# A change to a kernel

A Trainium2 kernel in raw Bass. Each change is traced through the code before it is run; then its result is given, and at the end why.

## The inputs

From the reference program:

~~~python
D_MODEL = 1024
BATCH = 1
SEQ = 256
DEPTH = 1
N_HEADS_A = 8
HEAD_DIM = 64
WIDTH_A = N_HEADS_A * HEAD_DIM
IDX_HEADS = 8
IDX_DIM = 64
TOPK_MAX = 256
N_HEADS_B = 8
WIDTH_B = N_HEADS_B * HEAD_DIM
N_BUCKETS = 32
MAX_DISTANCE = 128
PEER_HEADS = 8
N_KEYS = 128
N_EXPERTS = N_KEYS * N_KEYS
PEER_QDIM = 256
PEER_HALF = PEER_QDIM // 2
PEER_TOPK = 16
Q_BLOCK = 128
TOK_CHUNK = 128
EPS = 1e-6
IN_SPLIT_SIZES = (WIDTH_A, WIDTH_A, WIDTH_A,
                  IDX_HEADS * IDX_DIM, IDX_DIM, IDX_HEADS,
                  WIDTH_B, WIDTH_B, WIDTH_B,
                  D_MODEL, D_MODEL)
IN_WIDTH = 3 * WIDTH_A + IDX_HEADS * IDX_DIM + IDX_DIM + IDX_HEADS + 3 * WIDTH_B + 2 * D_MODEL
MEM_LEN = 256
CONV_CH = D_MODEL // 4
MOBA_WIDTH = D_MODEL // 2
N_MOBA_HEADS = MOBA_WIDTH // HEAD_DIM
GLA_WIDTH = D_MODEL // 4
N_GLA_HEADS = 4
GLA_DV = GLA_WIDTH // N_GLA_HEADS
GLA_DK = GLA_DV // 2
GLA_KEY_WIDTH = N_GLA_HEADS * GLA_DK
GLA_GATE_RANK = 16
GLA_CHUNK = 64
def setup_inputs(seed=0):
    out = dict(first_inputs(seed))
    for name, value in second_inputs(seed + 1).items():
        if name != "x":
            out[name + "_2"] = value
    return out
def setup_inputs(seed=0):
    import zlib
    import numpy as np
    out = dict(_drawn_inputs(seed))
    spreads = {}
    factors = {'b_ada': 3.869,
     'norm1_g': 3.13,
     'norm2_g': 2.907,
     'sc_conv_b_2': 6.102,
     'gla_b_gate_2': 8.0,
     'gla_norm_g_2': 4.015,
     'norm_xattn_g_2': 8.0,
     'norm_mem_g_2': 7.302,
     'ffn_conv_b_2': 23.552,
     'norm_ffn_g_2': 8.0}
    for name, (base, spread) in spreads.items():
        noise = np.random.default_rng([zlib.crc32(name.encode()), seed]).standard_normal(out[name].shape)
        drawn = base * np.exp(spread * noise) if base else spread * noise
        out[name] = __import__('jax').numpy.asarray(drawn.astype(out[name].dtype))
    for name, factor in factors.items():
        out[name] = (out[name] * factor).astype(out[name].dtype)
    return out
~~~

## The kernel

This version passes the check below. Parts that the changes do not touch are left out, as marked.

~~~python
import math
from contextlib import ExitStack
import numpy as np
import concourse.bass as bass
from concourse import mybir
from concourse.alu_op_type import AluOpType as ALU
ACT = mybir.ActivationFunctionType
F32 = mybir.dt.float32
U32 = mybir.dt.uint32
F32R = mybir.dt.float32r
AX = mybir.AxisListType.X
T = 256
NC = 2048
UNIT = 1024
# ... lines 15 to 18 left out
class Queues:
# ... lines 20 to 27 left out
    def do(self, eng, fn, *after, inc=True, apart=False):
        if eng != "tensor" and not apart:
            after = after + ((eng, self.sems[eng], self.count[eng]),)
        self.items[eng].append((after, fn, self.sems[eng] if inc else None, 1))
# ... lines 32 to 34 left out
    def load(self, eng, out, in_, *after):
        self.nload += 1
        sem = self.ctx.enter_context(self.nc.semaphore(f"dma{self.nload}"))
        return self.dma(eng, out, in_, sem, 1, *after)
    def dma(self, eng, out, in_, sem, nth, *after):
        e = self.engine(eng)
        self.items[eng].append((after, lambda: e.dma_start(out, in_), sem, 16))
# ... lines 42 to 47 left out
        for after, fn, sem, by in self.items[eng]:
# ... lines 49 to 58 left out
def build(nc, A, out, scratch):
    with ExitStack() as ctx:
        q = Queues(nc, ctx)
        V, S, G, TE = nc.vector, nc.scalar, nc.gpsimd, nc.tensor
        def sb(name, shape, dt=F32, where=ctx):
            return where.enter_context(nc.sbuf_tensor(name, shape, dt))
# ... lines 65 to 67 left out
        H = sb("H", [128, 2, 8, T], F32R)
        cst = sb("cst", [128, 768])
        vecs = sb("vecs", [128, A["vecs"].shape[1]])
        mod = sb("mod", [128, 48])
        sm = sb("sm", [128, 160])
        cond = sb("cond", [128, 8])
        rT = sb("rT", [128, 5, T])
        banks = [ctx.enter_context(nc.psum_tensor(f"bank{i}", [128, 512], F32)) for i in range(8)]
        bank_free = [None] * 8
        bank_at = [0]
        held = set()
        def take():
            assert len(held) < 8
            while bank_at[0] % 8 in held:
                bank_at[0] += 1
            i = bank_at[0] % 8
            bank_at[0] += 1
            held.add(i)
            return i
        def free(b, mark):
            bank_free[b] = mark
            held.discard(b)
        def room(n=1):
            return 8 - len(held) >= n + 2
        ident = cst[:, 0:128]
        ones = cst[:, 128:256]
# ... lines 94 to 97 left out
        def dve(fn, *after, **k):
            return q.do("vector", fn, *after, **k)
        def act(fn, *after, **k):
            return q.do("scalar", fn, *after, **k)
        def pool(fn, *after, **k):
            return q.do("gpsimd", fn, *after, **k)
        def pe(fn, *after, **k):
            return q.do("tensor", fn, *after, **k)
        def mm(o, l, r, start, stop, *after, inc=False):
            return pe(lambda: TE.matmul(o, l, r, start=start, stop=stop, skip_group_check=True), *after, inc=inc)
        def mm3(o, l, r, start, stop, *after, inc=False):
            mm(o, l[0], r[0], start, False, *after)
            mm(o, l[0], r[1], False, False)
            return mm(o, l[1], r[0], False, stop, inc=inc)
        jobs = []
        def spawn(gen):
            jobs.append(gen)
        def pump(conc=3):
            for g in list(jobs[:conc]):
                if next(g, "end") == "end":
                    jobs.remove(g)
# ... lines 119 to 123 left out
        def add_slots(name, aps):
            sets[name] = list(range(len(slot_ap), len(slot_ap) + len(aps)))
            for ap in aps:
                slot_sem.append(ctx.enter_context(nc.semaphore(f"slot{len(slot_ap)}")))
                slot_ap.append(ap)
                slot_uses.append(0)
                slot_free.append(())
# ... lines 131 to 134 left out
        queue, loaded, ready, turn = [], [], [], {}
# ... lines 136 to 138 left out
        part = {}
# ... lines 140 to 149 left out
        def plan(name, n, where, kind="split", width=UNIT):
# ... lines 151 to 154 left out
        def fetch():
            if len(loaded) == limit[0]:
                return False
            name, j, width, where, kind = queue[len(loaded)]
# ... lines 159 to 172 left out
        def prepare():
            name, j, width, where, kind = queue[len(ready)]
# ... lines 175 to 179 left out
            hi, lo = bufs[b]
            mh = act(lambda: S.copy(hi[:, 0:width], raw), m, free_at, apart=True)
            if share[0] and len(ready) % share[0] == 0:
                ml = pool(lambda: G.tensor_tensor(lo[:, 0:width], raw, hi[:, 0:width].bitcast(F32), ALU.subtract),
                          mh, free_at, apart=True)
            else:
                ml = dve(lambda: V.tensor_tensor(lo[:, 0:width], raw, hi[:, 0:width].bitcast(F32), ALU.subtract),
                         mh, free_at, apart=True)
            slot_free[s] = (ml,)
            ready.append(((hi, lo), ml, b))
        taken = [0]
        def unit(name, conc=3):
            while name != "w_ada" and queue[taken[0]][0] == "w_ada":
                ada_step()
            n = taken[0]
            taken[0] += 1
            assert queue[n][0] == name, (queue[n], name)
            while fetch():
                pass
            while len(ready) < min(len(loaded), n + ahead[0]) and (buf_free or queue[len(ready)][4] == "raw"):
                prepare()
            assert len(ready) > n
            pump(conc)
            data, m, s = ready[n]
            def done(mark):
                if queue[n][4] == "raw":
                    slot_free[s] = (mark,)
                elif s not in closed:
                    buf_free.append((s, mark))
            return data, m, done
        l_vecs = q.load("scalar", vecs[:, :], A["vecs"])
        l_cst = q.load("scalar", cst[:, :], A["cst"])
        l_x = q.load("scalar", xT[:, :, :], A["xT"])
        VO = A["voff"]
        def vec(name, j, n=1):
            o = VO[name] + j
            return vecs[:, o:o + n]
        def tri3(ap, n):
            return ap.rearrange("p (a b) -> p a b", a=n)
        def flat(ap):
# ... lines 220 to 245 stand in the diff
            m = dve(lambda: V.tensor_scalar(t, t, -0.5, 1.5, ALU.mult, ALU.add), m)
            return dve(lambda: V.tensor_tensor(r, r, t, ALU.mult), m)
        t_free = [None] * 3
        def sumsq():
            st = {"b": take(), "k": 0}
            def add(src, m):
                k = st["k"]
                st["k"] += 1
                t = rT[:, 2 + k % 2, :]
                m = act(lambda: S.activation(t, src, ACT.Square), m, t_free[k % 2], apart=True)
                t_free[k % 2] = st["last"] = mm(banks[st["b"]][:, 0:T], ones, t, k == 0, k == 7, m, l_cst,
                                                    bank_free[st["b"]], inc=True)
            st["add"] = add
            return st
        def norm(src, st, gain, m_free=(), shift=None, m_shift=(), dst=None, keep=None):
# ... lines 261 to 263 left out
            a = dve(lambda: V.tensor_scalar(ms, banks[b][:, 0:T], 1.0 / 1024, EPS, ALU.mult, ALU.add), st["last"], *m_free)
# ... lines 265 to 273 left out
            def scale(j):
# ... lines 275 to 279 left out
            for j in range(8):
                t, hi, lo = rT[:, 2 + j % 3, :], dst[:, 0, j, :], dst[:, 1, j, :]
# ... lines 282 to 295 left out
        def cut(hi, lo, src, *after):
            m = act(lambda: S.copy(hi, src), *after)
            return dve(lambda: V.tensor_tensor(lo, src, hi.bitcast(F32), ALU.subtract), m)
        def lin(name, ncols, rhs, m_rhs, evac, kt=8, conc=3, c0=0):
            at = {"left": 0}
            for p in range(c0 // 2, ncols // 2):
                b = None
                for j in range(2):
                    for k in range(kt):
                        if at["left"] == 0:
                            w, lw, done = unit(name, conc)
                            at.update(w=w, lw=lw, done=done, left=8)
                        if b is None:
                            b = take()
                        o = (8 - at["left"]) * 128
                        at["left"] -= 1
                        wh, wl = at["w"]
                        last = mm3(banks[b][:, j * T:(j + 1) * T], (wh[:, o:o + 128], wl[:, o:o + 128]), rhs(k),
                                   k == 0, k == kt - 1, at["lw"], m_rhs(k), bank_free[b],
                                   inc=(k == kt - 1 or at["left"] == 0))
                        if at["left"] == 0:
                            at["done"](last)
                evac(p, b, last)
        def lin_nat(name, lhs, m_lhs, width, evac):
            b2 = None
            kk = UNIT // width
            for c in range(8 // kk):
                w, lw, done = unit(name)
# ... lines 324 to 337 left out
        hk, hkt = of(H), of_t(H)
# ... lines 339 to 350 left out
        def attend(heads, qT, kT, vN, Y, y0, marks, bm, m_bm, W_of, st_all, scale, sc, m_free, ydone):
# ... lines 352 to 354 left out
            def item(pair, t, par):
# ... lines 356 to 360 left out
                W = 128 * nk
# ... lines 362 to 409 left out
                yb, fr, _ = state["y"][pair]
# ... lines 411 to 418 left out
                if state["y"][pair][2] == 4:
                    state["live"] = 0
                    for i in range(2):
                        j = 2 * pair + i
                        m = cut(Y[:, 0, y0 + j, :], Y[:, 1, y0 + j, :], banks[yb[i]][:, 0:T], last)
# ... lines 424 to 426 left out
            def run():
                lanes = []
                left = list(items)
                while left or lanes:
                    if len(lanes) < 3 and left:
                        if not lanes or lanes[-1][1] > 0:
                            lanes.append([item(*left.pop(0)), 0])
                    for ln in list(lanes):
                        ln[1] += 1
                        if next(ln[0], "end") == "end":
                            lanes.remove(ln)
                    yield
            return run()
        def parted(w, where, kind="split", width=UNIT):
# ... lines 441 to 447 stand in the diff
                plan("w_ada", 1, "far", "raw")
        parted([("w_pa", 4), ("w_o", 8)], "far")
        parted([("w_pq", 16), ("u", 128)], "four")
        plan("v", 2, "near")
        plan("v", 126, "four")
# ... lines 453 to 466 stand in the diff
        Ya = sb("Ya", [128, 2, 4, T], F32R, where=ph)
        off = [0]
        base = [PA]
        def scr(n):
            a = off[0]
            off[0] += n
            assert off[0] <= base[0].shape[1], off[0]
            return base[0][:, a:a + n]
# ... lines 475 to 502 stand in the diff
        reps, stores, l_bm, bias_end = [], [], [], []
        rbs = flat(sg)
        def bias_job():
            for h in range(8):
                o = 512 + 128 * h
                reps.append(dve(lambda h=h, o=o: V.tensor_copy(ohs[:, o:o + 128], ohs[:, 384 + h:385 + h].broadcast_to((32, 128))),
                                l_rb))
            for h in range(8):
                o = 512 + 128 * h
                b = take()
                rb = rbs[:, 384 * h:384 * h + 384]
                m = mm(banks[b][:, 0:384], ohs[:, o:o + 128], ohs[:, 0:384], True, True, reps[h], l_oh, bank_free[b], inc=True)
                w = dve(lambda b=b, rb=rb: V.tensor_copy(rb, banks[b][:, 0:384]), m)
                free(b, w)
                stores.append(q.load("gpsimd", scratch[h], rb, w))
                yield
            bias_end.append(m)
            for h in range(8):
                fl = scratch[h].rearrange("p n -> (p n)")
                src = fl[127:127 + 128 * 383].rearrange("(p n) -> p n", n=383)
                l_bm.append(q.load("gpsimd", bm[:, h, 128:384], src[:, 0:256], stores[h]))
        spawn(bias_job())
        qi_m = []
        lin("w_qi", 4, hk, mh, copy_to(flat(qiT), qi_m))
        w, lw, done = unit("w_ki")
        b = take()
        for k in range(8):
            last = mm3(banks[b][:, 0:T], (w[0][:, k * 128:(k + 1) * 128], w[1][:, k * 128:(k + 1) * 128]), hk(k),
                       k == 0, k == 7, lw, bank_free[b], inc=(k == 7))
# ... lines 532 to 544 stand in the diff
            m_rel_free = None
            for t in range(2):
                W = 128 * (t + 1)
                rel = relb.rearrange("p (a b) -> p a b", a=8)[:, :, 0:W]
                for par in range(2):
                    for g in range(2):
                        while not room(1):
                            yield
                        b = take()
                        hs = [par + 4 * g, par + 4 * g + 2]
                        rows = slice(64 * par, 64 * par + 64)
                        for i, h in enumerate(hs):
                            last = mm(banks[b][:, i * 256:i * 256 + W], qiT[rows, h // 2, t * 128:(t + 1) * 128],
                                      kiT[rows, 0:W], True, True, qi_m[-1], m_ki, bank_free[b], inc=(i == 1))
                        mr = act(lambda b=b, h=hs[0], rel=rel, W=W: S.activation(
                            rel[:, h:h + 3:2, :], tri3(banks[b][:, :], 2)[:, :, 0:W], ACT.Relu), last, m_rel_free)
                        free(b, mr)
                yield
                acc = wk[:, 0:W]
                m = dve(lambda rel=rel, acc=acc, t=t: V.tensor_scalar(acc, rel[:, 0, :], sm[:, 48 + 8 * t:49 + 8 * t], None, ALU.mult),
                        mr, m_wi)
                for h in range(1, 8):
                    m = dve(lambda rel=rel, acc=acc, t=t, h=h: V.scalar_tensor_tensor(
# ... lines 568 to 570 left out
                m = pool(lambda acc=acc, W=W, t=t: G.affine_select(out=acc, in_=acc, compare_op=ALU.is_ge, fill=LOW, base=128 * t,
                                                                  pattern=[[-1, W]], channel_multiplier=1), m)
                yield
                for r in range(8):
                    m = dve(lambda acc=acc: V.max(sm[:, 64:72], acc), m)
                    m = dve(lambda acc=acc: V.match_replace(acc, sm[:, 64:72], acc, GONE), m)
# ... lines 577 to 580 left out
                m = dve(lambda acc=acc, md=md: V.tensor_scalar(md, acc, -3.2e38, NEG, ALU.is_gt, ALU.mult), m)
                m_madd = pool(lambda md=md, W=W, t=t: G.affine_select(out=md, in_=md, compare_op=ALU.is_ge, fill=NEG, base=128 * t,
                                                                     pattern=[[-1, W]], channel_multiplier=1), m)
            m0 = pool(lambda: G.tensor_tensor(bm[:, :, 0:128], bm[:, :, 256:384],
                                              madd[:, 0:128].rearrange("p (a b) -> p a b", a=1).broadcast_to((128, 8, 128)), ALU.add),
                      m_madd, *l_bm)
            m_bm.append(pool(lambda: G.tensor_tensor(bm[:, :, 128:384], bm[:, :, 128:384],
                                                     madd[:, 128:384].rearrange("p (a b) -> p a b", a=1).broadcast_to((128, 8, 256)),
                                                     ALU.add), m0))
        spawn(index_job())
        qa_m, ka_m, va_m, qb_m, kb_m, vb_m = [], [], [], [], [], []
        lin("w_qb", 4, hk, mh, copy_to(qbT, qb_m))
        lin("w_kb", 4, hk, mh, copy_to(kbT, kb_m))
# ... lines 594 to 609 stand in the diff
                bs = [take() for _ in range(4)]
                ms = [None] * 4
                for i, b in enumerate(bs):
                    h = 4 * wave + i
                    r = slice(64 * (h % 2), 64 * (h % 2) + 64)
                    mm(banks[b][:, 0:256], kb3[r, h // 2, 0:128], qb3[r, h // 2, :], True, True,
                       qb_m[-1], kb_m[-1], bank_free[b])
                    last = mm(banks[b][:, 256:384], kb3[r, h // 2, 128:256], qb3[r, h // 2, 128:256], True, True, inc=True)
                    ms[i] = act(lambda b=b, i=i: S.activation(zs[i][0], banks[b][:, 0:384], ACT.Abs, scale=0.125),
                                last, *done_z[i], apart=True)
                yield
                mins = [dve(lambda b=b, i=i: V.tensor_scalar(zs[i][1], banks[b][:, 0:384], 0.125, 0.0, ALU.mult, ALU.min),
                            ms[i], *done_z[i], apart=True) for i, b in enumerate(bs)]
                ms = [act(lambda i=i: S.activation(zs[i][0], zs[i][0], ACT.Exp, scale=-1.0), ms[i], apart=True) for i in range(4)]
                yield
                ms = [act(lambda i=i: S.activation(zs[i][0], zs[i][0], ACT.Ln, bias=1.0), ms[i], apart=True) for i in range(4)]
# ... lines 626 to 631 stand in the diff
                    free(b, ms[i])
                    ms[i] = pool(lambda i=i: G.tensor_tensor(diagonals(zs[i][2]), diagonals(zs[i][2]), up2, ALU.mult), ms[i], l_cst,
                                 apart=True)
                yield
                yield
                for i in range(4):
                    while not room(1):
                        yield
                    b = take()
                    z2 = zs[i][2]
                    mm(banks[b][:, 0:256], tri_gt, z2[:, 0:256], True, False, ms[i], bank_free[b])
                    mm(banks[b][:, 128:256], ones, z2[:, 256:384], False, True)
                    last = mm(banks[b][:, 256:384], tri_gt, z2[:, 256:384], False, True, inc=True)
                    ms[i] = dve(lambda b=b, i=i: V.tensor_tensor(zs[i][1], zs[i][1], banks[b][:, 0:384], ALU.add), last)
# ... lines 646 to 648 left out
                for i in range(4):
                    m = act(lambda i=i: S.activation(zs[i][1], zs[i][1], ACT.Exp), ms[i], apart=True)
                    ms[i] = pool(lambda i=i: G.tensor_tensor(diagonals(zs[i][1]), diagonals(zs[i][1]), up2, ALU.mult), m, apart=True)
                yield
                yield
                for p in range(2):
                    while not room(1):
                        yield
                    yb = take()
                    fr = bank_free[yb]
                    for i in (2 * p, 2 * p + 1):
                        h = 4 * wave + i
                        z1 = zs[i][1]
                        o = banks[yb][64 * (h % 2):64 * (h % 2) + 64, :]
                        mm(o[:, 0:256], vb3[:, 0, 64 * h:64 * h + 64], z1[:, 0:256], True, False, ms[i], vb_m[-1], fr)
                        last = mm(o[:, 128:256], vb3[:, 1, 64 * h:64 * h + 64], z1[:, 256:384], False, True, inc=True)
                        done_z[i] = (last,)
                    j = 2 * wave + p
                    m = cut(Yb[:, 0, j, :], Yb[:, 1, j, :], banks[yb][:, 0:256], last)
# ... lines 668 to 674 stand in the diff
        lin_nat("w_va", hkt, mh, 512, nat_to(va, 512, va_m))
        def bm_a(h, t, W):
            a = 0 if t == 0 else 128
# ... lines 678 to 687 stand in the diff
            d = flat(sg[:, 2 * c:2 * c + 2, :])
            sg_m.append(act(lambda: S.activation(d, banks[b][:, :], ACT.Sigmoid), m, *stores))
            free(b, sg_m[-1])
        lin("w_g", 16, hk, mh, gate)
        M = H
        m_mg = [None] * 8
        def merge_b(c, b, m):
            g = flat(sg[:, 8 + 2 * c:8 + 2 * c + 2, :])
            n = dve(lambda: V.tensor_tensor(g, banks[b][:, :], g, ALU.mult), m, sg_m[-1])
            free(b, n)
        def merge_a(c, b, m):
            g = flat(sg[:, 2 * c:2 * c + 2, :])
            gb = flat(sg[:, 8 + 2 * c:8 + 2 * c + 2, :])
            n = dve(lambda: V.tensor_tensor(g, banks[b][:, :], g, ALU.mult), m)
            free(b, n)
            n = dve(lambda: V.tensor_tensor(g, g, gb, ALU.add), n)
            n = cut(flat(M[:, 0, 2 * c:2 * c + 2, :]), flat(M[:, 1, 2 * c:2 * c + 2, :]), g, n)
# ... lines 705 to 712 stand in the diff
                for j in range(2):
                    i = 2 * c + j
                    if col is None:
                        n = dve(lambda i=i, j=j: V.tensor_tensor(xT[:, i, :], banks[b][:, j * T:(j + 1) * T], xT[:, i, :], ALU.add), m)
                    else:
                        n = dve(lambda i=i, j=j: V.scalar_tensor_tensor(out=xT[:, i, :], in0=banks[b][:, j * T:(j + 1) * T],
                                                                        scalar=mod[:, col + i:col + i + 1], in1=xT[:, i, :],
                                                                        op0=ALU.mult, op1=ALU.add), m)
                    marks[i] = n
                free(b, n)
                m_x.append(n)
                def later():
                    yield
                    for i in (2 * c, 2 * c + 1):
                        sums["add"](xT[:, i, :], marks[i])
                spawn(later())
# ... lines 729 to 731 left out
        lin("w_o", 8, of(M), lambda k: m_mg[k], resid(16, sums))
        drain()
        ph.close()
        ph = ExitStack()
# ... lines 736 to 759 left out
        def peer_q(c, b, m):
# ... lines 761 to 763 left out
            def later():
                yield
                b = take()
                for t in range(2):
                    for j in range(2):
                        last = mm(banks[b][:, (2 * t + j) * 128:(2 * t + j + 1) * 128],
                                  z[:, j * T + t * 128:j * T + (t + 1) * 128],
                                  skt[:, (2 * c + j) * 128:(2 * c + j + 1) * 128], True, True, e, l_sk, bank_free[b], inc=True)
                qh_free[c % 3] = last
                x = act(lambda: S.copy(SC[:, :, 2 * c:2 * c + 2, :], banks[b][:, :].rearrange("p (t j n) -> p t j n", t=2, j=2)), last)
                free(b, x)
                m_s[c] = x
# ... lines 776 to 874 left out
        def tables(g):
            z, fr = tb[g % 3], tb_free[g % 3]
# ... lines 877 to 916 left out
        def coef(i):
            hi, lo = cf[i % 8]
# ... lines 919 to 923 left out
        for i in range(128):
            w, lw, done = unit("v")
            if i + 4 < 128:
                coef(i + 4)
            hi, lo = cf[i % 8]
# ... lines 929 to 935 left out
        m_pv = last
        ph.close()
        ph = ExitStack()
# ... lines 939 to 961 left out
        for d in range(4):
            b = take()
            for j in range(2):
                for t in range(2):
                    c = 2 * d + j
                    src = fn[:, t * 1024 + c * 128:t * 1024 + (c + 1) * 128]
                    last = pe(lambda b=b, j=j, t=t, src=src: TE.transpose(
                        banks[b][:, j * T + t * 128:j * T + (t + 1) * 128], src, ident), *m_f, bank_free[b])
            ev(d, b, last)
        memT = tri3(scr(2048), 8)
        bmm = tri3(scr(3072), 8)
        l_mem = q.load("scalar", memT, A["memT"], m_pv)
        l_bmm = q.load("scalar", bmm, A["bmm"], m_pv)
        mqT, mkT, mv = scr(1024), scr(1024), scr(1024)
        ccT = scr(512)
        uT = scr(2 * 258)
        ctmp = scr(512)
        gqk = scr(512)
        goT = scr(512)
        gv = scr(512)
        lrT = scr(256)
# ... lines 983 to 989 stand in the diff
            mem_s["add"](memT[:, j, :], l_mem)
        hm = norm(memT, mem_s, lambda j: vec("norm_mem_g", j), dst=Ym)
        x3 = norm(xT, sums, lambda j: vec("final_g", j), keep=xT)
        x_m = []
        lin("w2_xk", 2, of(Ym), lambda k: hm[k], copy_to(xkT, x_m))
        lin_nat("w2_xv", of_t(Ym), lambda k: hm[k], 256, nat_to(xv, 256, x_m))
        sums = sumsq()
        for j in range(8):
# ... lines 998 to 1004 stand in the diff
        z_m = []
        lin("w2_mq", 4, hk, mh3, copy_to(mqT, z_m))
        lin("w2_mk", 4, hk, mh3, copy_to(mkT, z_m))
        lin_nat("w2_mv", hkt, mh3, 512, nat_to(mv, 512, z_m))
        m_mo = z_m[-1]
        def bm_m(h, t, W):
            a = 0 if t == 0 else 128
            return bmm[:, h:h + 3:2, a:a + W]
        mb_done = {}
        spawn(attend(8, tri3(mqT, 4), tri3(mkT, 4), tri3(mv, 2), Ym, 2, lambda: [m_mo],
                     bm_m, lambda: [l_bmm], lambda t: t + 1, sm[:, 80:104], 0.125, sc_b, (m_mo,), mb_done))
        g_m = []
# ... lines 1017 to 1027 stand in the diff
            n = act(lambda: S.activation(goT, banks[b][:, :], ACT.Silu), m)
            free(b, n)
            g_m.append(n)
        lin("w2_go", 2, hk, mh3, go)
        m_go = g_m[-1]
        gla_m = []
        sc_g = sb("sc_g", [128, 1792], where=ph2)
        def gla_job():
# ... lines 1036 to 1038 left out
            while not room(1):
                yield
            b = take()
            for t in range(2):
                o_ = banks[b][:, t * 128:(t + 1) * 128]
                mm(o_, lrT[0:16, t * 128:(t + 1) * 128], gt[0:16, 1280:1408], True, False, m_lr, l_g, bank_free[b])
                last = mm(o_, ones[0:1, :], gt[0:1, 1408:1536], False, True, l_gb, inc=True)
            zg = banks[b][:, 0:256]
            mab = m = act(lambda: S.activation(la, zg, ACT.Abs), last)
            m = act(lambda: S.activation(la, la, ACT.Exp, scale=-1.0), m)
            m = act(lambda: S.activation(la, la, ACT.Ln, bias=1.0), m)
# ... lines 1050 to 1066 left out
            for c in range(4):
                act(lambda c=c: S.activation(kend[:, c * 64:(c + 1) * 64], bT[:, c * 64:(c + 1) * 64], ACT.Exp, scale=-1.0,
                                             bias=bT[:, c * 64 + 63:c * 64 + 64]), m)
# ... lines 1070 to 1184 left out
        m_x.clear()
        sums = sumsq()
        lin("w2_o", 8, of(Ym), m_cat, resid(None, sums))
        drain()
        h4 = norm(xT, sums, lambda j: vec("norm_xattn_g", j), dst=H)
        xqT = ctmp
        x_q = []
        lin("w2_xq", 2, hk, lambda k: h4[k], copy_to(xqT, x_q))
        xo_done = {}
        spawn(attend(4, tri3(xqT, 2), tri3(xkT, 2), tri3(xv, 2), Ym, 0, lambda: [x_q[-1], x_m[-1]],
                     None, lambda: [], lambda t: 2, sm[:, 80:104], 0.125, sc_b, (m_x[-1],), xo_done))
        drain()
        m_x.clear()
        sums = sumsq()
        lin("w2_xo", 8, of(Ym), lambda k: xo_done[k], resid(None, sums), kt=2)
        drain()
        x_end = m_x[-1]
        ph2.close()
        act_t = sb("act_t", [128, 2, 22, T], F32R, where=ph)
        split4 = sb("split4", [128, 4, 2, UNIT], F32R, where=ph)
# ... lines 1205 to 1236 stand in the diff
        done_ = []
        for j in range(8):
            done_.append(q.load("sync", out[:, j, :], xT[:, j, :], h6[j]))
        assert taken[0] == len(queue) == len(ready)
        block = ctx.enter_context(nc.Block())
        @block.sync
        def _(e):
            q.emit("sync", e)
# ... lines 1245 to 1258 left out
        ph.close()
# ... lines 1260 to 1264 left out
def constants():
# ... lines 1266 to 1281 left out
    for h in range(8):
        slope = f(2.0 ** -(h + 1))
        for t in range(2):
            q_, k_ = 128 * t + p[:, None], np.arange(128 * (t + 1))[None, :]
            v = np.where(q_ >= k_, -(slope * (q_ - k_).astype(f)), NEG)
            bmm[:, h, (0 if t == 0 else 128):(128 if t == 0 else 384)] = v
    return cst, oh, gc, bmm
def tiles(w, kt, per):
    K, N = w.shape
    a = w.reshape(kt, 128, N // 128, 128).transpose(2, 1, 0, 3).reshape(N // 128 // per, per, 128, kt * 128)
    return np.ascontiguousarray(a.transpose(0, 2, 1, 3).reshape(N // 128 // per, 128, per * kt * 128))
def rows(w, width):
    kk = NC // width
    a = w.reshape(8 // kk, kk, 128, width).transpose(0, 2, 1, 3)
    return np.ascontiguousarray(a.reshape(8 // kk, 128, NC))
def cols(v):
    v = v.reshape(-1)
    return v.reshape(-1, 128).T
def lay_out(i):
    f = {k: np.asarray(v) for k, v in i.items()}
    A = {}
    w = f["w_in"][0]
    o = np.cumsum([0, 512, 512, 512, 512, 64, 8, 512, 512, 512, 1024, 1024])
    part = [w[:, o[n]:o[n + 1]] for n in range(11)]
# ... lines 1306 to 1312 stand in the diff
    A["w_pa"], A["w_pb"] = tiles(f["w_proj_a"][0], 4, 4), tiles(f["w_proj_b"][0], 4, 4)
    A["w_o"] = tiles(f["w_out"][0], 8, 2)
    A["w_pq"] = tiles(f["peer_wq"][0], 8, 2)
    A["sub_keys"] = np.ascontiguousarray(f["peer_sub_keys"][0].reshape(16, 128, 128).transpose(2, 0, 1).reshape(128, 2048))
    A["u"] = np.ascontiguousarray(
        f["peer_u"][0].reshape(64, 2, 128, 8, 128).transpose(0, 4, 1, 3, 2).reshape(64, 128, 2048))
    A["v"] = np.ascontiguousarray(f["peer_v"][0].reshape(64, 2, 128, 1024).transpose(0, 2, 1, 3).reshape(64, 128, 2048))
    w = f["w_in_2"][0]
    o = np.cumsum([0, 256, 256, 256, 512, 512, 512, 128, 128, 256, 256, 16])
    p2 = [w[:, o[n]:o[n + 1]] for n in range(11)]
    A["w2_cb"], A["w2_cc"], A["w2_ch"] = (tiles(p2[n], 8, 2) for n in range(3))
# ... lines 1324 to 1336 stand in the diff
    A["w_up"] = tiles(ag(f["ffn_w_up_2"][0]), 8, 2)
    dn = pad(f["ffn_w_down_2"][0].T, 2816).T
    A["w_dn"] = np.ascontiguousarray(
        dn.reshape(22, 128, 8, 128).transpose(2, 0, 1, 3).reshape(22, 8, 128, 128).transpose(0, 2, 1, 3).reshape(22, 128, 1024))
    A["xT"] = np.ascontiguousarray(f["x"][0].T.reshape(8, 128, 256).transpose(1, 0, 2))
    A["memT"] = np.ascontiguousarray(f["mem_2"][0].T.reshape(8, 128, 256).transpose(1, 0, 2))
    A["rel_bias"] = f["rel_bias"]
    A["w_gate"] = f["gla_w_gate_2"][0]
    A["b_gate"] = f["gla_b_gate_2"]
    parts = [("c", cols(f["c"])), ("b_ada", cols(f["b_ada"])), ("norm1_g", cols(f["norm1_g"])),
# ... lines 1347 to 1350 left out
             ("gla_norm_g", np.concatenate([f["gla_norm_g_2"], f["gla_norm_g_2"]], 1).T),
             ("f_w", cols(ag(f["ffn_conv_w_2"][0]))), ("f_b", cols(ag(f["ffn_conv_b_2"])))]
    voff, n = {}, 0
    for name, a in parts:
        voff[name] = n
        n += a.shape[1]
    A["vecs"] = np.ascontiguousarray(np.concatenate([a for _, a in parts], 1))
    A["cst"], A["oh"], A["gcst"], A["bmm"] = constants()
    return A, voff
def kernel(**inputs):
# ... lines 1361 to 1364 left out
    A, feeds = {}, {}
    for name, a in arrays.items():
        A[name] = nc.dram_tensor(f"in_{name}", a.shape, mybir.dt.from_np(a.dtype), kind="ExternalInput").ap()
# ... lines 1368 to 1375 left out
~~~

## The check

Each version is built for the chip and then run in the instruction-level simulator with its race detector on. The run must end, and the outputs must be finite and agree with the reference within bounds. A version can fail by a data race, a semaphore race, a deadlock, NaN or inf, wrong values, a read of memory that it has not written, or a refusal by the build. The simulator fills memory that was never written with NaN and refuses most reads of bytes that still belong to an earlier tile.

## Change 1, to the kernel above

~~~diff
--- before.py
+++ after.py
@@ -220,26 +220,34 @@
             return ap.rearrange("p a b -> p (a b)")
         m_cond = act(lambda: S.activation(cond[:, :], vec("c", 0, 8), ACT.Silu), l_vecs)
         m_mod = []
-        ada_at = {"k": 0, "free": None}
+        ada_at = {"k": 0, "g": 0, "free": [None, None], "sum": None}
+        def ada_sum():
+            if ada_at["sum"]:
+                g, acc, m = ada_at["sum"]
+                ada_at["sum"] = None
+                b = take()
+                for j in range(8):
+                    last = mm(banks[b][:, j:j + 1], acc[:, j * 128:(j + 1) * 128], ones[:, 0:1], True, True,
+                              m, l_cst, bank_free[b], inc=(j == 7))
+                ada_at["free"][g % 2] = last
+                m_mod.append(dve(lambda: V.tensor_tensor(mod[:, 8 * g:8 * g + 8], banks[b][:, 0:8], vec("b_ada", 8 * g, 8), ALU.add),
+                                 last, l_vecs))
+                free(b, m_mod[-1])
         def ada_step():
-            k, g, acc = ada_at["k"], len(m_mod), ada_at["acc"]
+            ada_sum()
+            k, g = ada_at["k"], ada_at["g"]
+            acc = ada_at["acc"][:, g % 2, :]
             w, lw, done = unit("w_ada", 0)
             if k == 0:
-                m = dve(lambda: V.tensor_scalar(acc, w, cond[:, 0:1], None, ALU.mult), lw, m_cond, ada_at["free"])
+                m = dve(lambda: V.tensor_scalar(acc, w, cond[:, 0:1], None, ALU.mult), lw, m_cond, ada_at["free"][g % 2])
             else:
                 m = dve(lambda: V.scalar_tensor_tensor(out=acc, in0=w, scalar=cond[:, k:k + 1], in1=acc,
                                                        op0=ALU.mult, op1=ALU.add), lw)
             done(m)
             ada_at["k"] = (k + 1) % 8
             if k == 7:
-                b = take()
-                for j in range(8):
-                    last = mm(banks[b][:, j:j + 1], acc[:, j * 128:(j + 1) * 128], ones[:, 0:1], True, True,
-                              m, l_cst, bank_free[b], inc=(j == 7))
-                ada_at["free"] = last
-                m_mod.append(dve(lambda: V.tensor_tensor(mod[:, 8 * g:8 * g + 8], banks[b][:, 0:8], vec("b_ada", 8 * g, 8), ALU.add),
-                                 last, l_vecs))
-                free(b, m_mod[-1])
+                ada_at["sum"] = (g, acc, m)
+                ada_at["g"] = g + 1
         def newton(r, ms, t, m):
             m = dve(lambda: V.tensor_tensor(t, r, r, ALU.mult), m)
             m = dve(lambda: V.tensor_tensor(t, t, ms, ALU.mult), m)
@@ -441,7 +449,7 @@
             for nm, k in w:
                 plan(nm, k, where, kind, width)
         plan("w_ada", 16, "far", "raw")
-        parted([("w_qi", 4), ("w_ki", 1), ("w_qb", 4), ("w_kb", 4), ("w_vb", 4)], "far")
+        parted([("w_qi", 4), ("w_ki", 1), ("w_wi", 1), ("w_qb", 4), ("w_kb", 4), ("w_vb", 4)], "far")
         for nm, k in [("w_qa", 4), ("w_ka", 4), ("w_va", 4), ("w_g", 16), ("w_pb", 4)]:
             for i in range(k):
                 plan(nm, 1, "far")
@@ -453,14 +461,14 @@
         plan("w2_xk", 2, "four")
         plan("w2_xv", 1, "four")
         plan("w2_xv", 1, "far2")
-        parted([("w2_mq", 4), ("w2_mk", 4), ("w2_mv", 4), ("w2_gk", 2), ("w2_gv", 2), ("w2_go", 2), ("w2_cc", 2), ("w2_ch", 2),
+        parted([("w2_mq", 4), ("w2_mk", 4), ("w2_mv", 4), ("w2_gk", 2), ("w2_gv", 2), ("w2_lr", 1), ("w2_go", 2), ("w2_cc", 2), ("w2_ch", 2),
                 ("w2_cb", 2), ("w2_o", 8), ("w2_xq", 2), ("w2_xo", 2)], "far2")
         plan("w_up", 44, "far2")
         plan("w_dn", 22, "far2")
         limit[0] = [k[0] for k in queue].index("v") + 2
         ph = ExitStack()
-        far = sb("far", [128, 4, UNIT], where=ph)
-        add_slots("far", [far[:, i, :] for i in range(4)])
+        far = sb("far", [128, 3, UNIT], where=ph)
+        add_slots("far", [far[:, i, :] for i in range(3)])
         sets["far"] = sets["four"] + sets["far"]
         PA = sb("PA", [128, 20672], where=ph)
         Yb = sb("Yb", [128, 2, 4, T], F32R, where=ph)
@@ -475,28 +483,27 @@
         zbuf = sb("zbuf", [128, 2, 3, 384], where=ph)
         split1 = sb("split1", [128, 1, 2, UNIT], F32R, where=ph)
         add_bufs(split1, 1)
-        ada_at["acc"] = sb("ada_acc", [128, UNIT], where=ph)[:, :]
+        ada_at["acc"] = sb("ada_acc", [128, 2, UNIT], where=ph)
         qiT, kiT = tri3(scr(1024), 4), scr(256)
         qaT, kaT, va = scr(1024), scr(1024), scr(1024)
         qbT, kbT, vb = scr(1024), scr(1024), scr(1024)
         sg = tri3(scr(4096), 16)
         bm = tri3(scr(3072), 8)
         madd = scr(384)
-        relb = scr(2048)
+        relw = scr(2304)
+        relb, wk = relw[:, 0:2048], relw[:, 2048:2304]
         sc_a = scr(3072)
-        wk = scr(256)
-        wiw = scr(64)
         sums = sumsq()
         for j in range(8):
             sums["add"](xT[:, j, :], l_x)
         for c in range(16):
             ada_step()
+        ada_sum()
         m_mod1 = m_mod[1]
         m = dve(lambda: V.tensor_scalar(sm[:, 32:40], mod[:, 8:16], 1.0, None, ALU.add), m_mod1)
         m_A1 = dve(lambda: V.tensor_tensor(sm[:, 24:32], sm[:, 32:40], vec("norm1_g", 0, 8), ALU.mult), m)
         h1 = norm(xT, sums, lambda j: sm[:, 24 + j:25 + j], [m_A1], shift=lambda j: mod[:, j:j + 1], m_shift=[m_mod1], dst=H)
         mh = lambda k: h1[k]
-        l_wi = q.load("scalar", wiw, A["w_wi"])
         ohs = sc_a[0:32, :]
         l_oh = q.load("scalar", ohs[:, 0:384], A["oh"])
         l_rb = q.load("scalar", ohs[:, 384:392], A["rel_bias"])
@@ -532,13 +539,20 @@
         done(last)
         m_ki = act(lambda b=b: S.copy(kiT, banks[b][:, 0:T]), last)
         free(b, m_ki)
+        w, lw, done = unit("w_wi")
+        b = take()
+        for k in range(8):
+            last = mm3(banks[b][:, 0:T], (w[0][:, k * 128:(k + 1) * 128], w[1][:, k * 128:(k + 1) * 128]), hk(k),
+                       k == 0, k == 7, lw, bank_free[b], inc=(k == 7))
+        done(last)
+        wiT = wk
+        m = act(lambda b=b: S.copy(wiT, banks[b][:, 0:T]), last)
+        free(b, m)
         b = take()
         for t in range(2):
-            for k in range(8):
-                for s2 in range(2):
-                    last = mm(banks[b][:, 8 * t:8 * t + 8], hkt(k, t)[s2].bitcast(F32), wiw[:, 8 * k:8 * k + 8],
-                              k == 0 and s2 == 0, k == 7 and s2 == 1, l_wi, bank_free[b], inc=(k == 7 and s2 == 1))
-        m_wi = dve(lambda b=b: V.tensor_scalar(sm[:, 48:64], banks[b][:, 0:16], (64 ** -0.5) * (8 ** -0.5), None, ALU.mult), last)
+            last = pe(lambda b=b, t=t: TE.transpose(banks[b][:, 128 * t:128 * t + 128], wiT[:, 128 * t:128 * t + 128], ident),
+                      m, bank_free[b])
+        m_wi = dve(lambda b=b: V.tensor_scalar(tri3(sm[:, 48:64], 2), tri3(banks[b][:, 0:256], 2)[:, :, 0:8], (64 ** -0.5) * (8 ** -0.5), None, ALU.mult), last)
         free(b, m_wi)
         m_bm = []
         def index_job():
@@ -594,16 +608,15 @@
         lin_nat("w_vb", hkt, mh, 512, nat_to(vb, 512, vb_m))
         qb3, kb3, vb3 = tri3(qbT, 4), tri3(kbT, 4), tri3(vb, 2)
         yb_done = {}
-        zs = [flat(zbuf[:, i, :, :]) for i in range(2)] + [sc_a[:, 0:1152], sc_a[:, 1152:2304]]
+        zs = [flat(zbuf[:, i, :, :]) for i in range(2)] + [relw[:, 0:1152], relw[:, 1152:2304]]
         zs = [[z[:, i * 384:(i + 1) * 384] for i in range(3)] for z in zs]
         up2 = up_strict.rearrange("p (o i) -> p o i", o=1).broadcast_to((128, 2, 128))
         def diagonals(z):
             return tri3(z, 3)[:, 0:3:2, :]
-        stick_end = []
         def stick_job():
-            while not bias_end:
-                yield
-            done_z = [tuple(bias_end)] * 4
+            while not m_bm:
+                yield
+            done_z = [tuple(m_bm)] * 4
             for wave in range(2):
                 while not room(4):
                     yield
@@ -626,6 +639,7 @@
                 yield
                 ms = [dve(lambda i=i: V.tensor_tensor(zs[i][1], zs[i][1], zs[i][0], ALU.subtract), mins[i], ms[i], apart=True)
                       for i in range(4)]
+                yield
                 for i, b in enumerate(bs):
                     ms[i] = dve(lambda b=b, i=i: V.scalar_tensor_tensor(out=zs[i][2], in0=banks[b][:, 0:384], scalar=-0.125, in1=zs[i][1],
                                                                         op0=ALU.mult, op1=ALU.add), ms[i], *done_z[i], apart=True)
@@ -668,7 +682,6 @@
                     free(yb, m)
                     yb_done[j] = m
                     yield
-            stick_end.append(last)
         spawn(stick_job())
         lin("w_qa", 4, hk, mh, copy_to(qaT, qa_m))
         lin("w_ka", 4, hk, mh, copy_to(kaT, ka_m))
@@ -678,10 +691,10 @@
             return bm[:, h:h + 3:2, a:a + W]
         ya_done = {}
         def attend_a():
-            while not (m_bm and stick_end):
+            while not m_bm:
                 yield
             yield from attend(8, tri3(qaT, 4), tri3(kaT, 4), tri3(va, 2), Ya, 0, lambda: [qa_m[-1], ka_m[-1], va_m[-1]],
-                              bm_a, lambda: m_bm, lambda t: t + 1, sm[:, 80:104], 0.125, sc_a, (m_bm[-1], stick_end[0]), ya_done)
+                              bm_a, lambda: m_bm, lambda t: t + 1, sm[:, 80:104], 0.125, sc_a, (m_bm[-1], bias_end[0]), ya_done)
         spawn(attend_a())
         sg_m = []
         def gate(c, b, m):
@@ -705,8 +718,11 @@
             m_mg[2 * c] = m_mg[2 * c + 1] = n
         lin("w_pb", 8, of(Yb), lambda k: yb_done[k], merge_b, kt=4)
         drain()
+        while queue[taken[0]][0] == "w_ada":
+            ada_step()
         close_bufs()
         lin("w_pa", 8, of(Ya), lambda k: ya_done[k], merge_a, kt=4)
+        ada_sum()
         m_x = []
         def resid(col, sums):
             def evac(c, b, m):
@@ -983,7 +999,6 @@
         xkT, xv = scr(512), scr(512)
         sc_b = scr(3072)
         gt = scr(2560)
-        lrw = scr(128)
         drain()
         mem_s = sumsq()
         for j in range(8):
@@ -998,7 +1013,6 @@
             sums["add"](xT[:, j, :], x3[j])
         h3 = norm(xT, sums, lambda j: vec("norm_mix_g", j), dst=H)
         mh3 = lambda k: h3[k]
-        l_lr = q.load("scalar", lrw, A["w2_lr"][0], m_pv)
         l_g = q.load("scalar", gt[0:16, 1280:1408], A["w_gate"], m_pv)
         l_gb = q.load("scalar", gt[0:1, 1408:1536], A["b_gate"], m_pv)
         l_gc = q.load("scalar", gt[:, 1536:1792], A["gcst"], m_pv)
@@ -1017,11 +1031,12 @@
         lin("w2_gk", 2, hk, mh3, copy_to(gqk, g_m))
         lin_nat("w2_gv", hkt, mh3, 256, nat_to(gv, 256, g_m))
         m_gv = g_m[-1]
+        w, lw, done = unit("w2_lr")
         b = take()
         for k in range(8):
-            for s2 in range(2):
-                last = mm(banks[b][0:16, 0:T], lrw[:, k * 16:(k + 1) * 16], hk(k)[s2].bitcast(F32), k == 0 and s2 == 0,
-                          k == 7 and s2 == 1, l_lr, bank_free[b], inc=(k == 7 and s2 == 1))
+            last = mm3(banks[b][:, 0:T], (w[0][:, k * 128:(k + 1) * 128], w[1][:, k * 128:(k + 1) * 128]), hk(k),
+                       k == 0, k == 7, lw, bank_free[b], inc=(k == 7))
+        done(last)
         m_lr = act(lambda b=b: S.copy(lrT[0:16, :], banks[b][0:16, 0:T]), last)
         free(b, m_lr)
         def go(c, b, m):
@@ -1205,32 +1220,37 @@
         add_bufs(split4, 4, x_end)
         ahead[0] = 7
         share[0] = 3
-        tmp = sb("ftmp", [128, 3, 768], where=ph)
+        tmp = sb("ftmp", [128, 4, 768], where=ph)
         h5 = norm(xT, sums, lambda j: vec("norm_ffn_g", j), dst=H)
-        m_act = []
+        m_act = {}
         def ffn(c, b, m):
-            a, g, e = (tmp[:, c % 3, i * 256:(i + 1) * 256] for i in range(3))
-            fr = m_act[c - 3] if c >= 3 else m_x[-1]
+            a, g, e = (tmp[:, c % 4, i * 256:(i + 1) * 256] for i in range(3))
+            fr = m_act[c - 4] if c >= 4 else m_x[-1]
             bank = banks[b]
-            for j, d in ((0, a), (1, g)):
-                i = 2 * c + j
-                z = bank[:, j * T:(j + 1) * T]
-                mk = act(lambda d=d, z=z, i=i: S.activation(d, z, ACT.Identity, bias=vec("f_b", i), scale=vec("f_w", 2 * 44 + i)), m, fr)
-            for j, d in ((0, a), (1, g)):
-                i = 2 * c + j
-                z = bank[:, j * T:(j + 1) * T]
-                n = dve(lambda d=d, z=z, i=i: V.scalar_tensor_tensor(out=d[:, 1:256], in0=z[:, 0:255], scalar=vec("f_w", 44 + i),
-                                                                     in1=d[:, 1:256], op0=ALU.mult, op1=ALU.add), mk)
-                n = dve(lambda d=d, z=z, i=i: V.scalar_tensor_tensor(out=d[:, 2:256], in0=z[:, 0:254], scalar=vec("f_w", i),
-                                                                     in1=d[:, 2:256], op0=ALU.mult, op1=ALU.add), n)
-                if j == 0:
-                    ea = act(lambda: S.activation(e, a, ACT.Silu), n)
-            free(b, n)
-            n = dve(lambda: V.tensor_tensor(e, e, g, ALU.mult), n, ea)
-            m_act.append(cut(act_t[:, 0, c, :], act_t[:, 1, c, :], e, n))
-        lin("w_up", 44, hk, lambda k: h5[k], ffn)
+            parts = [(d, bank[:, j * T:(j + 1) * T], 2 * c + j) for j, d in ((0, a), (1, g))]
+            mk = [act(lambda d=d, z=z, i=i: S.activation(d, z, ACT.Identity, bias=vec("f_b", i), scale=vec("f_w", 2 * 44 + i)),
+                      m, fr, apart=True) for d, z, i in parts]
+            def later():
+                yield
+                n = [dve(lambda d=d, z=z, i=i: V.scalar_tensor_tensor(out=d[:, 1:256], in0=z[:, 0:255], scalar=vec("f_w", 44 + i),
+                                                                      in1=d[:, 1:256], op0=ALU.mult, op1=ALU.add),
+                         mk[x], apart=True) for x, (d, z, i) in enumerate(parts)]
+                n = [dve(lambda d=d, z=z, i=i: V.scalar_tensor_tensor(out=d[:, 2:256], in0=z[:, 0:254], scalar=vec("f_w", i),
+                                                                      in1=d[:, 2:256], op0=ALU.mult, op1=ALU.add),
+                         n[x], apart=True) for x, (d, z, i) in enumerate(parts)]
+                free(b, n[1])
+                ea = act(lambda: S.activation(e, a, ACT.Silu), n[0], fr, apart=True)
+                yield
+                x = dve(lambda: V.tensor_tensor(e, e, g, ALU.mult), n[1], ea, apart=True)
+                hi, lo = act_t[:, 0, c, :], act_t[:, 1, c, :]
+                x = act(lambda: S.copy(hi, e), x, apart=True)
+                yield
+                m_act[c] = dve(lambda: V.tensor_tensor(lo, e, hi.bitcast(F32), ALU.subtract), x, apart=True)
+            spawn(later())
+        lin("w_up", 44, hk, lambda k: h5[k], ffn, conc=6)
         m_x.clear()
         sums = sumsq()
+        pump(6)
         lin("w_dn", 8, of(act_t), lambda k: m_act[k], resid(None, sums), kt=22)
         drain()
         h6 = norm(xT, sums, lambda j: vec("final_norm_g", j), keep=xT)
@@ -1306,7 +1326,8 @@
     A["w_ada"] = np.ascontiguousarray(f["w_ada"][0].reshape(8, 128, 6, 1024).transpose(2, 0, 1, 3).reshape(48, 128, 1024))
     A["w_qa"], A["w_ka"], A["w_qi"] = tiles(part[0], 8, 2), tiles(part[1], 8, 2), tiles(part[3], 8, 2)
     A["w_ki"] = tiles(np.concatenate([part[4], part[4]], 1), 8, 1)
-    A["w_wi"] = np.ascontiguousarray(part[5].reshape(8, 128, 8).transpose(1, 0, 2).reshape(128, 64))
+    pad = lambda a, n: np.concatenate([a, np.zeros((a.shape[0], n - a.shape[1]), a.dtype)], 1)
+    A["w_wi"] = tiles(pad(part[5], 128), 8, 1)
     A["w_va"], A["w_vb"] = rows(part[2], 512), rows(part[8], 512)
     A["w_qb"], A["w_kb"] = tiles(part[6], 8, 2), tiles(part[7], 8, 2)
     A["w_g"] = tiles(np.concatenate([part[9], part[10]], 1), 8, 2)
@@ -1324,13 +1345,12 @@
     A["w2_mq"], A["w2_mk"], A["w2_mv"] = tiles(p2[3], 8, 2), tiles(p2[4], 8, 2), rows(p2[5], 512)
     A["w2_gk"] = tiles(np.concatenate([p2[6], p2[7]], 1), 8, 2)
     A["w2_gv"], A["w2_go"] = rows(p2[8], 256), tiles(p2[9], 8, 2)
-    A["w2_lr"] = np.ascontiguousarray(p2[10].reshape(8, 128, 16).transpose(1, 0, 2).reshape(1, 128, 128))
+    A["w2_lr"] = tiles(pad(p2[10], 128), 8, 1)
     A["w2_o"] = tiles(f["w_out_2"][0], 8, 2)
     A["w2_xq"] = tiles(f["xattn_wq_2"][0], 8, 2)
     kv = f["xattn_wkv_2"][0]
     A["w2_xk"], A["w2_xv"] = tiles(kv[:, 0:256], 8, 2), rows(kv[:, 256:512], 256)
     A["w2_xo"] = tiles(f["xattn_wo_2"][0], 2, 8)
-    pad = lambda a, n: np.concatenate([a, np.zeros((a.shape[0], n - a.shape[1]), a.dtype)], 1)
     def ag(a):
         x, y = pad(a[:, :2752], 2816).reshape(-1, 22, 1, 128), pad(a[:, 2752:], 2816).reshape(-1, 22, 1, 128)
         return np.concatenate([x, y], 2).reshape(a.shape[0], 5632)
~~~

### Trace

1. The diff, in order.
- Ada: `ada_at["acc"]` becomes two tiles chosen by `g % 2`. The eight column matmuls and the `mod` write move to `ada_sum()`, called at the next step.
- Plan: units `w_wi` and `w2_lr` join the queue. `far` goes from 4 to 3 slots.
- Scratch: `relw` of 2304 columns holds `relb` and `wk`. `wiw` and its load go.
- `w_wi`: an `mm3` product into one bank, an ACT copy to `wk`, two transposes into a second bank, then a DVE scale into `sm[:, 48:64]`.
- Stick job: `zs[2]`, `zs[3]` move from `sc_a` to `relw`; the gate is `m_bm`; one `yield` is added.
- `attend_a` no longer waits for `stick_end`.
- Ada steps are flushed before `close_bufs()`, with `ada_sum()` after `w_pa`.
- `lrw` gives way to unit `w2_lr`.
- FFN: four tmp sets, a staged `later()`, a dict `m_act`, many `apart=True`.
- Host: `pad` moves up; `tiles` is used for both new units.

2. Ada trips. For g=0, k=0 writes acc 0 with `free[0]` None; k=7 stores `(0, acc, m)`. The next step first issues 8 matmuls on acc 0, sets `free[0]`, then writes acc 1. At g=2, k=0 waits `ada_at["free"][0]`, set when g=0 was summed. The last group, g=5, is summed by the `ada_sum()` after `w_pa`, before `ph.close()`. `m_mod[1]` exists because `ada_sum()` follows the 16 steps. Closed by those lines.

3. Space in PA: 1024+256 + 3·1024 + 3·1024 + 4096 + 3072 + 384 + 2304 + 3072 = 20352, below 20672. `far` loses 4 KiB and `ada_acc` gains 4 KiB. `ftmp` grows by 3 KiB in a phase whose total cannot be formed from the printed lines.

4. Unit `w_wi`. `tiles(pad(part[5], 128), 8, 1)` gives shape (1, 128, 1024), one split unit, as `w_ki` has. Queue order qi, ki, wi, qb equals code order; gk, gv, lr, go too. `pad` is defined before its first use. The copy writes all of `wk`, 256 columns; each transpose reads 128 of them after `m`, so tokens land on partitions and heads 0..7 in columns 0..7. The DVE views are [128,2,8] on both sides. Does the index job overwrite `wk` too early? Its first write waits `m_wi`, which waits the second transpose. Ordered.

5. Stick in `relw`. Can `zs[2]` or `zs[3]` overwrite `relb` or `wk` while the index job reads them? `done_z = [tuple(m_bm)] * 4` holds the last Pool add, behind `m0`, behind `m_madd`, behind the DVE chain over `acc` and `rel`. Every first write to `zs` carries `*done_z[i]`. Ordered.

6. `sc_a` in attention: `(m_bm[-1], bias_end[0])`. The bias matmul that sets `bias_end` is the last PE reader of `ohs`, and `bias_job` precedes the gate in the job list. `sg` still waits `*stores`. Closed.

7. `lin("w_pb")` reads `yb_done[k]` while tracing. Is the stick job finished by then, given that it now starts after the index job and shares banks with attention? About 41 pumps lie between. The yields in lines 577 to 580, 646 to 648 and inside `attend` are left out, so the count cannot be completed and the verdict does not rest on it.

8. FFN bookkeeping. Each `later()` needs four `next` calls and each column pair gives two pumps, so `m_act[c - 4]` exists at c=4 and at c=21. For `w_dn`: c=21 gets its first call in `pump(6)`, the others in units 0, 1 and 2. Key 21 is read in unit 2, after that unit's pump. It exists in time. Key 20 is set one unit earlier.

9. FFN data. `a`, `g`, `e` of set c % 4 are rewritten after `fr = m_act[c - 4]`, the last reader of `e`; the Silu and the product come before it. `x` waits `n[1]` and `ea`; `lo` waits the `hi` copy. `free(b, n[1])` names the last DVE count, so the next matmul waits for both parts' readers. The data is ordered.

10. FFN bank access. The old code rebinds `mk` in its loop, so both first DVE operations waited the second ACT read of the bank. The new code is
`mk = [act(... S.activation(d, z, ACT.Identity ...), m, fr, apart=True) for d, z, i in parts]`, then
`dve(... in0=z[:, 0:255] ..., mk[x], apart=True)`.
For c=0, `mk[0]` reads bank columns 0:256 and `mk[1]` reads 256:512, both of one bank on all partitions. If the ACT counts are s+1 and s+2, the first DVE operation waits only s+1. Does anything order it against `mk[1]`?

11. Testing that. `apart=True` removes the DVE's own-queue wait, and that would not cover ACT anyway. `mk[1]` waits `m` and `fr`, both already met by `mk[0]`, so it starts directly behind it. The `yield` before the DVE part only changes the order in which instructions are written and adds no semaphore. Once `mk[0]` completes, ScalarE reads columns 256:512 while VectorE may read columns 0:255 of the same bank. The Trainium skill's PSUM page states that ScalarE and VectorE on one bank and quadrant at once raise PSUM_COLLISION, read against read and disjoint columns included. Nothing prints an edge from `mk[1]` to that DVE operation. The second part is covered, since its operation waits s+2.

12. Comparison with neighbouring code. In the stick job `mins` waits `ms[i]`, the Abs that reads the same bank, though it uses no byte that Abs writes; `cut` runs its DVE read after its ACT read. Both keep the two engines apart on a bank. The new FFN drops that separation for part 0, in 22 column pairs.

13. Other banks. `w2_lr` writes 128 rows, and ACT reads 16 after `last`. The transposes fill a fresh bank read only after the second. No conflict there.

14. Weighing. The ada rotation, `wk` reuse, `relw` aliasing and FFN dict keys close. The trace-time readiness of `yb_done` stays open because its lines are left out. The unordered ScalarE and VectorE reads of one FFN bank stand on every column pair, and VectorE idleness at that moment is enough to overlap them. The forecast is a PSUM bank conflict in the FFN, uncertain only in how strictly read against read is checked.

Verdict before the run: it fails with a data race (chance of passing: 36 in 100).

### Result

The version passed the check.

## Why change 1 passed

A near version read memory that it had not written, or went out of bounds:

~~~text
RuntimeError: Attempt to read data for sbuf tensor mod (id: 12) accessed memory that's uninitialized
~~~

From that version to this one:

~~~diff
--- before.py
+++ after.py
@@ -719,7 +719,9 @@
         lin("w_pb", 8, of(Yb), lambda k: yb_done[k], merge_b, kt=4)
         drain()
-        ada_sum()
+        while queue[taken[0]][0] == "w_ada":
+            ada_step()
         close_bufs()
         lin("w_pa", 8, of(Ya), lambda k: ya_done[k], merge_a, kt=4)
+        ada_sum()
         m_x = []
         def resid(col, sums):
~~~

The weak place is the last w_ada group. The plan loop puts `plan("w_ada", 1, "far", "raw")` after each of 4+4+4+16+4 = 32 weight units, so with the first 16 there are 48, and the last follows the last w_pb unit. That unit is k=7 of g=5. It only stores `ada_at["sum"] = (g, acc, m)`; `mod[:, 40:48]` is written by the next `ada_sum()`.

In the near version `ada_sum()` stands after `drain()`, before that unit has been taken, so it finds nothing pending. The first `unit("w_pa")` then runs `ada_step()` and stores group 5, and no later call sums it. The message, `sbuf tensor mod ... uninitialized`, fits: columns 40 to 47 are likely the ones read. The message names no column, and their reader is in lines left out.

Here `while queue[taken[0]][0] == "w_ada":` takes the unit before `close_bufs()`, and the `ada_sum()` after `lin("w_pa", ...)` writes the columns. The moved call decides: by the code, `unit()` would have taken the pending unit anyway (loop alone or moved call alone: not run). The rule comes from the code: a deferred sum needs a call after its last step.

On a chip. No chip run of this version is shown, and a pass in the simulator leaves that open.

The trace in hindsight. Step 11 went wrong in "Nothing prints an edge". It looked only at semaphores between `mk[1]` and the first DVE operation, not at what stands ahead of that operation on VectorE. By `pump` order, job c-1 runs before job c. Its `act(lambda: S.copy(hi, e), ...)` is queued behind `mk[1]` of c, and its `m_act[c] = dve(...)`, which waits that copy, is queued ahead of c's first DVE operation. The Trainium skill's PSUM page calls both queues strict FIFO, so for c from 1 to 21 the bank reads are kept apart. For c=0 the `lo` subtractions in `prepare()` likely do it: they wait ACT copies behind `mk[1]`, and `share[0] = 3` puts at most one of two successive ones on Pool.

The last sentence of step 12 and the forecast of step 14 fall with it, since the separation is not dropped; step 10 states the direct waits correctly and only asks the question. Step 8 also miscounts one place: job 20 gets its third call in `pump(6)` and its fourth in `w_dn` unit 0, so key 20 is set two units before key 21, not one; its conclusion stands. Step 2 closed the real risk correctly but did not count the 48 units or place the last one.

To carry over. When a change defers the last stage of a staged computation, place the final unit in the plan and check that a flush follows it. Before claiming a PSUM bank conflict, trace which waits already stand ahead on each in-order engine queue.
